# Two-layer transformer with differential, dilated and memory attention and routed experts

A Trainium2 kernel in raw Bass, and a series of changes to it. Each change is traced through the code, then its result is given.

The kernel runs as a chain of stages, most with their own SBUF and PSUM buffers and semaphores, and each engine's program is written out in a block. Projections split their fp32 operands into a high and a low F32R part and add three matmul products. `attention_stage` passes each unit through scores, maximum, exponential, transposes in `t_ps`, a copy to `eT` and the product with the values, with two slots for most buffers and counted semaphores between PE, ScalarE and VectorE. `Hidden` streams expert weights through two slots while `route_stage` and `gate_stage` run, and `expert_stage` then accumulates the gated experts in PSUM over all chunks. Within a block, order between engines comes from a `wait_ge` against a `then_inc` or a priming `sem_inc`.

## The inputs

The reference program's inputs, by name, type and shape:

~~~text
x: float32 [1, 512, 1024]
mem: float32 [1, 256, 1024]
norm_mix: float32 [2, 1024]
a_w_in: float32 [1, 1024, 2560]
a_lambda: float32 [1, 4, 64]
a_subln: float32 [1, 128]
b_w_in: float32 [1, 1024, 2560]
norm_mem: float32 [2, 1024]
w_mem_kv: float32 [2, 1024, 512]
w_out: float32 [2, 1024, 1024]
norm_ffn: float32 [2, 1024]
peer_wq: float32 [2, 1024, 2048]
peer_keys: float32 [2, 8, 2, 128, 128]
peer_u: float32 [2, 16384, 1024]
peer_v: float32 [2, 16384, 1024]
shared_norm: float32 [1024]
shared_w_kv: float32 [1024, 4608]
final_norm: float32 [1024]
~~~

## The kernel

This version passes the check below. Parts that the changes do not touch are left out, as marked.

~~~python
import math
from contextlib import ExitStack
import numpy as np
import concourse.bass as bass
from concourse import mybir
F32 = mybir.dt.float32
F32R = mybir.dt.float32r
BF16 = mybir.dt.bfloat16
U32 = mybir.dt.uint32
ALU = mybir.AluOpType
ACT = mybir.ActivationFunctionType
AX = mybir.AxisListType
ds = bass.ds
P = 128
D = 1024
S = 512
M = 256
HD = 64
KC = D // P
TT = S // P
MT = M // P
EPS = 1e-5
ROPE_DIMS = HD // 4
THETA = 500000.0
DIFF_HEADS = 6
MEM_HEADS = 4
DIL_HEADS = 12
DIL = 4
WINDOW0 = 128
DIL2 = 16
LAMBDA_INIT = 0.8 - 0.6 * math.exp(0.0)
SCALE = HD ** -0.5
NEG = -1e30
HEADS = 8
TOPK = 16
NK = 128
LOWEST = -3.4e38
HC = 2
CH = 2 * HC
NCH = NK // CH
TB = 32
NTB = S // TB
G_MIX0, G_MIX1, G_MEM0, G_MEM1, G_FFN0, G_FFN1, G_SHARED = range(7)
class Steps:
    def __init__(self, eng, sem):
        self.eng, self.sem, self.n, self.turn = eng, sem, 0, 0
# ... lines 47 to 49 left out
    def wait(self):
        self.eng.wait_ge(self.sem, self.turn + self.n)
# ... lines 52 to 54 left out
class Stage:
    def __init__(self, nc, name):
        self.nc, self.name, self.ctx, self.sems = nc, name, ExitStack(), []
    def sb(self, name, shape, dt=F32):
        return self.ctx.enter_context(self.nc.sbuf_tensor(f"{self.name}_{name}", shape, dt))
    def ps(self, name, shape, dt=F32):
        return self.ctx.enter_context(self.nc.psum_tensor(f"{self.name}_{name}", shape, dt))
    def sem(self, name):
        self.sems.append(self.nc.alloc_semaphore(f"{self.name}_{name}"))
        return self.sems[-1]
    def __enter__(self):
        return self
# ... lines 67 to 71 left out
def load_stage(nc, name, pairs):
    with Stage(nc, name) as st:
        loaded = [st.sem(f"loaded{n}") for n in range(len(pairs))]
        with nc.Block() as block:
            @block.sync
            def _(sp):
                for n, (dst, src) in enumerate(pairs):
                    sp.dma_start(dst, src).then_inc(loaded[n], 16)
                for sem in loaded:
                    sp.wait_ge(sem, 16)
def rstd_stage(nc, name, src, width, out):
    n_src = len(src)
    with Stage(nc, name) as st:
# ... lines 85 to 87 left out
        with nc.Block() as block:
            @block.vector
            def _(dve):
                for n in range(n_src):
                    if n:
                        dve.wait_ge(squared, n)
                    dve.tensor_tensor_reduce(junk[:, :], src[n], src[n], 1.0, 0.0, ALU.mult, ALU.add,
                                             ssq[:, n:n + 1]).then_inc(squared, 1)
                dve.wait_ge(squared, n_src)
                dve.tensor_scalar(ssq[:, :], ssq[:, :], 1.0 / width, EPS, ALU.mult, ALU.add).then_inc(meaned, 1)
                dve.wait_ge(rooted, 1)
                dve.reciprocal(out, ssq[:, :]).then_inc(done, 1)
                dve.wait_ge(done, 1)
            @block.scalar
            def _(act):
                act.wait_ge(meaned, 1)
                act.activation(ssq[:, :], ssq[:, :], ACT.Sqrt).then_inc(rooted, 1)
def turn_stage(nc, name, ident, parts, out, gain):
    out_hi, out_lo = out
    n_part = len(parts)
    with Stage(nc, name) as st:
# ... lines 109 to 111 left out
        rows_ready, turned, hi_ready, moved = [st.sem(s) for s in ("rows_ready", "turned", "hi_ready", "moved")]
        def moves(f):
            if parts[0][2](f) is None:
                return [(out_hi[:, f, 0:n_part * P], out_lo[:, f, 0:n_part * P], bank[:, f % 4, 0:n_part * P])]
            return [(p[2](f)[0], p[2](f)[1], bank[:, f % 4, n * P:(n + 1) * P]) for n, p in enumerate(parts)]
        with nc.Block() as block:
            @block.tensor
            def _(pe):
                for f in range(KC):
                    if f >= 4:
                        pe.wait_ge(moved, f - 3)
                    for n, (view, col, _) in enumerate(parts):
                        if rowscaled and f == 0:
                            pe.wait_ge(rows_ready, n + 1)
                        rows = scaled[:, n, f * P:(f + 1) * P] if rowscaled else view[:, f * P:(f + 1) * P]
                        last = pe.transpose(bank[:, f % 4, n * P:(n + 1) * P], rows, ident[:, :])
                    last.then_inc(turned, 1)
            @block.scalar
            def _(act):
                for f in range(KC):
                    act.wait_ge(turned, f + 1)
                    for hi, _, fr in moves(f):
                        last = act.activation(hi, fr, ACT.Copy, scale=1.0 if gain(f) is None else gain(f))
                    last.then_inc(hi_ready, 1)
            @block.vector
            def _(dve):
                if rowscaled:
                    for n, (view, col, _) in enumerate(parts):
                        dve.tensor_scalar(scaled[:, n, :], view, col, None, ALU.mult).then_inc(rows_ready, 1)
                for f in range(KC):
                    dve.wait_ge(hi_ready, f + 1)
                    for hi, lo, fr in moves(f):
                        last = dve.scalar_tensor_tensor(out=lo, in0=fr, scalar=1.0 if gain(f) is None else gain(f),
                                                        in1=hi.bitcast(F32), op0=ALU.mult, op1=ALU.subtract)
                    last.then_inc(moved, 1)
                dve.wait_ge(moved, KC)
def feature_proj_stage(nc, name, w_dram, first, n_tiles, h, cols, out, rope=None):
    turns = n_tiles // 2
    h_hi, h_lo = h
    with Stage(nc, name) as st:
# ... lines 152 to 158 left out
        if rope:
# ... lines 160 to 163 left out
            sin_ready, swapped, rot_done = [st.sem(s) for s in ("sin_ready", "swapped", "rot_done")]
        def flat(t, u):
            return t[:, u, :, :].rearrange("p k f -> p (k f)")
        with nc.Block() as block:
            @block.sync
            def _(sp):
                for u in range(2):
                    sp.dma_start(w[:, u, :, :], w_dram[first + u]).then_inc(w_loaded[u], 16)
                if turns > 1:
                    with sp.Fori(1, turns) as i:
                        for u in range(2):
                            sp.wait_ge(lo_ready, i * 2 + (u - 1))
                            sp.dma_start(w[:, u, :, :], w_dram[ds(i * 2 + (first + u), 1)]
                                         .rearrange("o p k f -> (o p) k f")).then_inc(w_loaded[u], 16)
            @block.scalar
            def _(act):
                with act.Fori(0, turns) as i:
                    for u in range(2):
                        act.wait_ge(w_loaded[u], i * 16 + 16)
                        act.wait_ge(summed, i * 2 + (u + 1))
                        act.activation(flat(w_hi, u), flat(w, u), ACT.Copy).then_inc(hi_ready, 1)
            @block.gpsimd
            def _(pool):
                with pool.Fori(0, turns) as i:
                    for u in range(2):
                        pool.wait_ge(hi_ready, i * 2 + (u + 1))
                        pool.tensor_tensor(flat(w_lo, u), flat(w, u), flat(w_hi, u).bitcast(F32),
                                           ALU.subtract).then_inc(lo_ready, 1)
            @block.tensor
            def _(pe):
                pe.sem_inc(summed, 2)
                def product(i, u):
                    pe.wait_ge(lo_ready, i * 2 + (u + 1))
                    pe.wait_ge(bank_free, i * 2 + (u + 1))
                    for k in range(KC):
# ... lines 199 to 234 left out
                def finish(i, u):
                    dve.wait_ge(swapped, i * 2 + (u + 1))
                    dve.wait_ge(bank_free, i * 2 + (u + 3))
                    dve.tensor_tensor(out[:, ds(i * 2 + u, 1), 0:cols].rearrange("p o c -> p (o c)"),
                                      rbank[:, u, 0:cols], tcos[:, u, 0:cols], ALU.add).then_inc(rot_done, 1)
# ... lines 240 to 256 left out
def token_proj_stage(nc, name, w_dram, first, n_chunks, cw, lhs, out, add=False):
    tiles = len(lhs)
    KS = 2
    NS = KC // KS
    with Stage(nc, name) as st:
# ... lines 262 to 269 left out
        with nc.Block() as block:
            @block.sync
            def _(sp):
                for c in range(n_chunks):
                    if c >= 2:
                        sp.wait_ge(lo_ready, (c - 1) * NS)
                    sp.dma_start(w[:, c % 2, :, :], w_dram[first + c]).then_inc(w_loaded[c % 2], 16)
            @block.scalar
            def _(act):
                for c in range(n_chunks):
                    act.wait_ge(w_loaded[c % 2], 16 * (c // 2 + 1))
                    if c >= 2:
                        act.wait_ge(summed, (c - 1) * tiles)
                    for s in range(NS):
                        act.activation(piece(w_hi, c, s), piece(w, c, s), ACT.Copy).then_inc(hi_ready, 1)
            @block.gpsimd
            def _(pool):
                for c in range(n_chunks):
                    for s in range(NS):
                        pool.wait_ge(hi_ready, c * NS + s + 1)
                        pool.tensor_tensor(piece(w_lo, c, s), piece(w, c, s), piece(w_hi, c, s).bitcast(F32),
                                           ALU.subtract).then_inc(lo_ready, 1)
            @block.tensor
            def _(pe):
                for c in range(n_chunks):
                    for t in range(tiles):
                        n = c * tiles + t
                        if n >= 4:
                            pe.wait_ge(moved, n - 3)
                        for k in range(KC):
                            if t == 0 and k % KS == 0:
                                pe.wait_ge(lo_ready, c * NS + k // KS + 1)
                            for s, (a, b) in enumerate(((0, w_hi), (0, w_lo), (1, w_hi))):
                                mm = pe.matmul(bank[:, n % 4, 0:cw], lhs[t](c, k, a), b[:, c % 2, k, :],
                                               start=(k == 0 and s == 0), stop=(k == KC - 1 and s == 2))
                        mm.then_inc(summed, 1)
            @block.vector
            def _(dve):
                for c in range(n_chunks):
                    for t in range(tiles):
                        n = c * tiles + t
                        dve.wait_ge(summed, n + 1)
                        to = out(t, c)
                        if add:
                            dve.tensor_tensor(to, bank[:, n % 4, 0:cw], to, ALU.add).then_inc(moved, 1)
                        else:
                            dve.tensor_copy(to, bank[:, n % 4, 0:cw]).then_inc(moved, 1)
def attention_stage(nc, name, ident, units, width, vw, neg_lam=None):
    diff = neg_lam is not None
    n_units = len(units)
    with Stage(nc, name) as st:
        e = st.sb("e", [P, 2, 2, 512])
        eT = st.sb("eT", [P, 2, 768 if not diff else 512])
        comb = st.sb("comb", [P, 2, 512]) if diff else None
        stat = st.sb("stat", [P, 2, 8])
        s_ps = st.ps("s_ps", [P, 2, 2, 512])
        t_ps = st.ps("t_ps", [P, 2, 512])
        o_ps = st.ps("o_ps", [P, 2, 512])
        scored, maxed, biased, exped, mixed, turned, t_moved, valued, o_moved, own = [
            st.sem(s) for s in ("scored", "maxed", "biased", "exped", "mixed", "turned", "t_moved",
                                "valued", "o_moved", "own")]
        def n_cols(n):
            return units[n][3] if diff else width
        def movers(n):
            w = len(units[n][1]) * P
            return 4 * P if split else w, w
        def turned_cols(lo, hi):
            return t_ps[:, :, :].rearrange("p a b -> p (a b)")[:, lo:hi]
        split = not diff and width > 4 * P
        moves = 2 if split else 1
        with nc.Block() as block:
            @block.tensor
            def _(pe):
                def scores(n):
                    if n >= 2:
                        pe.wait_ge(exped, n - 1)
                    for col, q, k, mask in units[n][0]:
                        b, c0, w = col // 512, col % 512, k.shape[-1]
                        to = s_ps[:, n % 2, b, c0:c0 + w]
                        mm = pe.matmul(to, q, k, start=True, stop=mask is None, skip_group_check=True)
                        if mask is not None:
                            m, off, idb = mask
                            mm = pe.matmul(s_ps[:, n % 2, b, c0 + off:c0 + off + m.shape[-1]], idb, m,
                                           start=False, stop=True, skip_group_check=True)
                    mm.then_inc(scored, 1)
                def values(n):
                    pe.wait_ge(mixed if diff else exped, n + 1)
                    if n >= 1:
                        pe.wait_ge(t_moved, moves * n)
                    blocks = units[n][1]
                    for b in range(len(blocks)):
                        fr = comb[:, n % 2, b * P:(b + 1) * P] if diff else \
                            e[:, n % 2, b // 4, (b % 4) * P:(b % 4 + 1) * P]
                        mm = pe.transpose(t_ps[:, b // 4, (b % 4) * P:(b % 4 + 1) * P], fr, ident[:, :])
                    mm.then_inc(turned, 1)
                def outputs(n):
                    pe.wait_ge(t_moved, moves * (n + 1))
                    if n >= 2:
                        pe.wait_ge(o_moved, n - 1)
                    blocks = units[n][1]
                    for b, v in enumerate(blocks):
                        mm = pe.matmul(o_ps[:, n % 2, 0:vw], eT[:, n % 2, b * P:(b + 1) * P], v,
                                       start=(b == 0), stop=(b == len(blocks) - 1))
                    mm.then_inc(valued, 1)
                scores(0)
                for n in range(n_units):
                    if n + 1 < n_units:
                        scores(n + 1)
                    if n:
                        outputs(n - 1)
                    values(n)
                outputs(n_units - 1)
            @block.scalar
            def _(act):
                def move_turned(n):
                    act.wait_ge(turned, n + 1)
                    if n >= 2:
                        act.wait_ge(valued, n - 1)
                    cut = movers(n)[0]
                    act.activation(eT[:, n % 2, 0:cut], turned_cols(0, cut), ACT.Copy).then_inc(t_moved, 1)
                for n in range(n_units):
                    act.wait_ge(biased, n + 1)
                    if n >= 2:
                        act.wait_ge(mixed if diff else turned, n - 1)
                    w = n_cols(n)
                    if diff:
                        for p in range(2):
                            ins = act.activation(e[:, n % 2, p, 0:w], s_ps[:, n % 2, p, 0:w], ACT.Exp,
                                                 bias=stat[:, n % 2, 2 + p:3 + p], scale=SCALE,
                                                 accum_out=stat[:, n % 2, 4 + p:5 + p])
                    else:
                        ins = act.activation(
                            e[:, n % 2, :, :].rearrange("p a b -> p (a b)")[:, 0:w],
                            s_ps[:, n % 2, :, :].rearrange("p a b -> p (a b)")[:, 0:w], ACT.Exp,
                            bias=stat[:, n % 2, 2:3], scale=SCALE, accum_out=stat[:, n % 2, 4:5])
                    ins.then_inc(exped, 1)
                    if n:
                        move_turned(n - 1)
                move_turned(n_units - 1)
            @block.vector
            def _(dve):
                step = Steps(dve, own)
                def move_turned(n):
                    dve.wait_ge(turned, n + 1)
                    if n >= 2:
                        dve.wait_ge(valued, n - 1)
                    cut, w = movers(n)
                    dve.tensor_copy(eT[:, n % 2, cut:w], turned_cols(cut, w)).then_inc(t_moved, 1)
                def finish(n):
                    dve.wait_ge(valued, n + 1)
                    dve.tensor_scalar(units[n][2], o_ps[:, n % 2, 0:vw], stat[:, n % 2, 6:7], None,
                                      ALU.mult).then_inc(o_moved, 1)
                for n in range(n_units):
                    w = n_cols(n)
                    dve.wait_ge(scored, n + 1)
                    if diff:
                        dve.tensor_reduce(stat[:, n % 2, 0:2], s_ps[:, n % 2, :, 0:w], AX.X, ALU.max).then_inc(maxed, 1)
                    else:
                        dve.tensor_reduce(stat[:, n % 2, 0:1],
                                          s_ps[:, n % 2, :, :].rearrange("p a b -> p (a b)")[:, 0:w],
                                          AX.X, ALU.max).then_inc(maxed, 1)
                    dve.wait_ge(maxed, n + 1)
                    k = 2 if diff else 1
                    if n >= 2:
                        dve.wait_ge(exped, n - 1)
                    dve.tensor_scalar(stat[:, n % 2, 2:2 + k], stat[:, n % 2, 0:k], -SCALE, None,
                                      ALU.mult).then_inc(biased, 1)
                    if n and split:
                        move_turned(n - 1)
                    if n >= 2:
                        finish(n - 2)
                        dve.wait_ge(o_moved, n - 1)
                    dve.wait_ge(exped, n + 1)
                    step(dve.reciprocal(stat[:, n % 2, 6:6 + k], stat[:, n % 2, 4:4 + k]))
                    if diff:
                        step(dve.scalar_tensor_tensor(out=stat[:, n % 2, 7:8], in0=stat[:, n % 2, 4:5],
                                                      scalar=neg_lam, in1=stat[:, n % 2, 7:8],
                                                      op0=ALU.mult, op1=ALU.mult))
                        if n >= 2:
                            dve.wait_ge(turned, n - 1)
                        dve.scalar_tensor_tensor(out=comb[:, n % 2, 0:w], in0=e[:, n % 2, 1, 0:w],
                                                 scalar=stat[:, n % 2, 7:8], in1=e[:, n % 2, 0, 0:w],
                                                 op0=ALU.mult, op1=ALU.add).then_inc(mixed, 1)
                if split:
                    move_turned(n_units - 1)
                for n in range(max(0, n_units - 2), n_units):
                    finish(n)
def lambda_stage(nc, lam_rows, neg_lam):
    with Stage(nc, "lam") as st:
        junk = st.sb("junk", [P, HD])
        dots = st.sb("dots", [P, 2])
        dotted, exped, own = st.sem("dotted"), st.sem("exped"), st.sem("own")
        with nc.Block() as block:
            @block.vector
            def _(dve):
                for n in range(2):
                    dve.tensor_tensor_reduce(junk[:, :], lam_rows[:, 2 * n * HD:(2 * n + 1) * HD],
                                             lam_rows[:, (2 * n + 1) * HD:(2 * n + 2) * HD], 1.0, 0.0,
                                             ALU.mult, ALU.add, dots[:, n:n + 1]).then_inc(dotted, 1)
                    dve.wait_ge(dotted, n + 1)
                dve.wait_ge(exped, 1)
                step = Steps(dve, own)
                step(dve.tensor_tensor(neg_lam, dots[:, 1:2], dots[:, 0:1], ALU.subtract))
                step(dve.tensor_scalar(neg_lam, neg_lam, -LAMBDA_INIT, None, ALU.add))
            @block.scalar
            def _(act):
                act.wait_ge(dotted, 2)
                act.activation(dots[:, :], dots[:, :], ACT.Exp).then_inc(exped, 1)
# ... lines 478 to 484 left out
            def _(dve):
                step = Steps(dve, own)
                view = o[:, :, 0:DIFF_HEADS * P]
                step(dve.tensor_tensor(sq[:, :, :], view, view, ALU.mult))
                for t in range(TT):
                    step.mark(dve.tensor_reduce(ss[:, t * DIFF_HEADS:(t + 1) * DIFF_HEADS],
                                                sq[:, t, :].rearrange("p (h c) -> p h c", c=P), AX.X, ALU.add))
                step(dve.tensor_scalar(gain_out, gain, 1.0 - LAMBDA_INIT, None, ALU.mult))
                dve.tensor_scalar(ss[:, :], ss[:, :], 1.0 / P, EPS, ALU.mult, ALU.add).then_inc(meaned, 1)
                dve.wait_ge(rooted, 1)
                step(dve.reciprocal(ss[:, :], ss[:, :]))
                for t in range(TT):
                    for h in range(DIFF_HEADS):
                        n = t * DIFF_HEADS + h
                        step.mark(dve.tensor_scalar(o[:, t, h * P:(h + 1) * P], o[:, t, h * P:(h + 1) * P],
                                                    ss[:, n:n + 1], None, ALU.mult))
                step.wait()
            @block.scalar
            def _(act):
                act.wait_ge(meaned, 1)
                act.activation(ss[:, :], ss[:, :], ACT.Sqrt).then_inc(rooted, 1)
class Hidden:
    def __init__(self, st, x_hi, x_lo, u_dram, h_dram, first):
        self.x_hi, self.x_lo, self.u_dram, self.h_dram, self.first = x_hi, x_lo, u_dram, h_dram, first
        self.raw = st.sb("u_raw", [P, 2, HC, KC, P])
        self.hi = st.sb("u_hi", [P, 2, HC, KC, P], F32R)
        self.lo = st.sb("u_lo", [P, 2, HC, KC, P], F32R)
        self.h_sb = st.sb("h_sb", [P, 2, HC, S])
        self.h_ps = st.ps("h_ps", [P, HC, 512])
        self.loaded = [st.sem(f"u_loaded{u}") for u in range(2)]
        self.stored = [st.sem(f"h_stored{u}") for u in range(2)]
        self.hi_ready, self.lo_ready, self.hidden, self.gelued = [
            st.sem(s) for s in ("hi_ready", "lo_ready", "hidden", "gelued")]
    def flat(self, t, u, b):
        return t[:, u, b, :, :].rearrange("p k i -> p (k i)")
    def load(self, sp, m, u, wait=True):
        if wait:
            sp.wait_ge(self.lo_ready, m * (2 * HC) + HC * (u - 1))
        sp.dma_start(self.raw[:, u, :, :, :], self.u_dram[ds(m * 2 + (self.first + u), 1)]
                     .rearrange("o p b k i -> (o p) b k i")).then_inc(self.loaded[u], 16)
    def store(self, sp, m, u):
        sp.wait_ge(self.gelued, m * (2 * HC) + HC * (u + 2))
        sp.dma_start(self.h_dram[ds(m + self.first // 2, 1), :, HC * u:HC * (u + 1), :]
                     .rearrange("o i b t -> (o i) b t"), self.h_sb[:, u, :, :]).then_inc(self.stored[u], 16)
    def stored_all(self, sp, chunks):
        for u in range(2):
            sp.wait_ge(self.stored[u], 16 * (chunks // 2 + 1))
    def prime_scalar(self, act):
        act.sem_inc(self.gelued, HC)
        for u in range(2):
            act.sem_inc(self.stored[u], 16)
    def split_hi(self, act, m, u):
        act.wait_ge(self.loaded[u], m * 16 + 16)
        act.wait_ge(self.hidden, m * (2 * HC) + HC * (u + 1))
        for b in range(HC):
            act.activation(self.flat(self.hi, u, b), self.flat(self.raw, u, b), ACT.Copy).then_inc(self.hi_ready, 1)
    def gelu(self, act, m, u, blocks=range(HC)):
        if blocks[0] == 0:
            act.wait_ge(self.stored[u], m * 16 + 16)
        for b in blocks:
            act.wait_ge(self.hidden, m * (2 * HC) + (HC * (u + 2) + b + 1))
            act.activation(self.h_sb[:, u, b, :], self.h_ps[:, b, :], ACT.Gelu).then_inc(self.gelued, 1)
    def split_lo(self, pool, m, u):
        for b in range(HC):
            pool.wait_ge(self.hi_ready, m * (2 * HC) + (HC * u + b + 1))
            pool.tensor_tensor(self.flat(self.lo, u, b), self.flat(self.raw, u, b),
                               self.flat(self.hi, u, b).bitcast(F32), ALU.subtract).then_inc(self.lo_ready, 1)
    def prime_tensor(self, pe):
        pe.sem_inc(self.hidden, 2 * HC)
    def product(self, pe, m, u, part, parts):
        steps = [(b, k, s) for b in range(HC) for k in range(KC) for s in range(3)]
        n = len(steps) // parts
        for at in range(part * n, (part + 1) * n):
            b, k, s = steps[at]
            if k == 0 and s == 0:
                pe.wait_ge(self.lo_ready, m * (2 * HC) + (HC * u + b + 1))
                pe.wait_ge(self.gelued, m * (2 * HC) + (HC * u + b + 1))
            w, mv = ((self.hi, self.x_hi), (self.lo, self.x_hi), (self.hi, self.x_lo))[s]
            last = k == KC - 1 and s == 2
            mm = pe.matmul(self.h_ps[:, b, :], w[:, u, b, k, :], mv[:, k, :], start=(k == 0 and s == 0), stop=last)
            if last:
                mm.then_inc(self.hidden, 1)
def route_stage(nc, name, ident, iota16, keysT, qT, routeT, experts):
    HP = 2 * HEADS
    PER = NK // HC // 2 // TT
    HM = PER // 2
    HK = HEADS * TOPK
    with Stage(nc, name) as st:
# ... lines 573 to 596 left out
        with nc.Block() as block:
            @block.sync
            def _(sp):
                def load_q(t):
                    sp.dma_start(q_tile[:, :, :], qT[:, :, ds(t * P, P)]).then_inc(q_loaded, 16)
                def turn(t, last):
                    for c in range(PER):
                        if c == 2 and not last:
                            sp.wait_ge(scored, t + 1)
                            load_q(t + 1)
                        if not last or c < PER - 2:
                            hid.load(sp, t * HM + (c // 2 + 1), c % 2)
                        hid.store(sp, t * HM + c // 2, c % 2)
                sp.dma_start(q_tile[:, :, :], qT[:, :, 0:P]).then_inc(q_loaded, 16)
                for u in range(2):
                    sp.dma_start(hid.raw[:, u, :, :, :], hid.u_dram[u]).then_inc(hid.loaded[u], 16)
                with sp.Fori(0, TT - 1) as t:
                    turn(t, False)
                turn(TT - 1, True)
                hid.stored_all(sp, PER * TT)
            @block.gpsimd
            def _(pool):
                with pool.Fori(0, TT * HM) as m:
                    for u in range(2):
                        hid.split_lo(pool, m, u)
            @block.tensor
            def _(pe):
                hid.prime_tensor(pe)
                with pe.Fori(0, TT) as t:
# ... lines 626 to 638 left out
                    pe.transpose(t_ps[:, 2 * P:3 * P], gate[:, :, :].rearrange("p h k -> p (h k)"),
                                 ident[:, :]).then_inc(turned, 1)
            @block.scalar
            def _(act):
# ... lines 643 to 663 left out
            def _(dve):
                dve.sem_inc(done, 1)
                step = Steps(dve, own)
                def settled():
                    step.wait()
                    dve.memset(idle[:, :], 0.0)
                def top16(n, val, at, src, left):
                    for r in range(n):
                        step.mark(dve.max(val[:, r, 0:8], src[:, r, :]))
# ... lines 673 to 683 left out
                with dve.Fori(0, TT) as t:
# ... lines 685 to 697 left out
                    dve.tensor_tensor(shifted[:, :, :], top[:, :, :],
                                      top[:, :, 0:1].broadcast_to([P, HEADS, TOPK]),
                                      ALU.subtract).then_inc(shift_done, 1)
                    flat = top_at[:, :, :].rearrange("p h k -> p (h k)")
                    step.mark(dve.tensor_scalar(pos[:, 0, :], flat, 4, None, ALU.logical_shift_right))
# ... lines 703 to 720 left out
                    assert step.n == steps, (step.n, steps)
                    dve.wait_ge(turned, t + 1)
                    dve.tensor_scalar(routeT[:, :, ds(t * P, P)],
                                      t_ps[:, 0:3 * P].rearrange("p (a b) -> p a b", b=P), 1.0, None,
                                      ALU.mult).then_inc(done, 1)
def gate_stage(nc, name, iota_row, routeT, g_dram, experts):
    BATCH = 8
    SLOTS = 2 * BATCH
    PARTS = TB // 4 // 2
    with Stage(nc, name) as st:
# ... lines 731 to 742 left out
        with nc.Block() as block:
# ... lines 744 to 765 left out
            @block.gpsimd
            def _(pool):
                with pool.Fori(0, NTB) as m:
                    for u in range(2):
                        hid.split_lo(pool, m, u)
            @block.tensor
            def _(pe):
                hid.prime_tensor(pe)
                pe.sem_inc(multiplied, SLOTS)
                with pe.Fori(0, NTB) as i:
                    for v in range(TB):
                        if v % 4 == 0:
                            q = v // 4
                            hid.product(pe, i, q // PARTS, q % PARTS, PARTS)
                            pe.wait_ge(moved, i * (TB // 4) + q + 1)
                        if v % BATCH == 0:
                            pe.wait_ge(hot, i * (TB // BATCH) + (v // BATCH + 1))
                        to = bank[:, q % 4, (v % 4) * NK:(v % 4 + 1) * NK]
                        pe.matmul(to, rows[:, v % SLOTS, :], cols_hi[:, v % SLOTS, :], start=True, stop=False)
                        pe.matmul(to, rows[:, v % SLOTS, :], cols_lo[:, v % SLOTS, :],
                                  start=False, stop=True).then_inc(multiplied, 1)
            @block.scalar
            def _(act):
# ... lines 789 to 792 left out
                def move(pair, b, q):
                    act.wait_ge(multiplied, pair * (2 * TB) + (b * TB + 4 * q + 4 + SLOTS))
                    act.activation(gbuf[b][:, :, 4 * q:4 * q + 4].rearrange("p j t -> p t j"),
                                   bank[:, q % 4, :].rearrange("p (t j) -> p t j", j=NK), ACT.Copy).then_inc(moved, 1)
                def block_of_tokens(pair, b, last):
                    act.wait_ge(stored[b], pair * 16 + 16)
# ... lines 799 to 813 left out
            def _(sp):
# ... lines 815 to 822 left out
                for u in range(2):
                    sp.dma_start(hid.raw[:, u, :, :, :], hid.u_dram[hid.first + u]).then_inc(hid.loaded[u], 16)
                with sp.Fori(0, NTB // 2 - 1) as pair:
                    for b in range(2):
# ... lines 827 to 832 left out
def expert_stage(nc, name, v_dram, h_dram, g_dram, x):
    HALF = D // 2
    with Stage(nc, name) as st:
# ... lines 836 to 844 left out
        v_hi_ready, v_lo_ready, weighted, w_hi_ready, w_lo_ready, valued, added = [
            st.sem(s) for s in ("v_hi_ready", "v_lo_ready", "weighted", "w_hi_ready", "w_lo_ready",
                                "valued", "added")]
        def flat(t, u):
            return t[:, u, :, :].rearrange("p b d -> p (b d)")
        with nc.Block() as block:
            @block.sync
            def _(sp):
                def load(m, u, wait):
                    if wait:
                        sp.wait_ge(w_lo_ready, m * 2 + (u - 1))
                    sp.dma_start(w_raw[:, u, :, :], h_dram[ds(m * 2 + u, 1)]
                                 .rearrange("o i b t -> (o i) b t")).then_inc(h_loaded[u], 16)
                    sp.dma_start(g_sb[:, u, :, :, :], g_dram[:, 0:NTB, ds((m * 2 + u) * CH, CH), :])\
                        .then_inc(g_loaded[u], 16)
                    if wait:
                        sp.wait_ge(v_lo_ready, m * (2 * CH) + (u - 1) * CH)
                    sp.dma_start(v_raw[:, u, :, :], v_dram[ds(m * 2 + u, 1)]
                                 .rearrange("o i b d -> (o i) b d")).then_inc(v_loaded[u], 16)
                for u in range(2):
                    load(0, u, False)
                with sp.Fori(1, NCH // 2) as m:
                    for u in range(2):
                        load(m, u, True)
            @block.scalar
            def _(act):
                with act.Fori(0, NCH // 2) as m:
                    for u in range(2):
                        act.wait_ge(valued, m * 2 + (u + 1))
                        act.wait_ge(weighted, m * 2 + (u + 1))
                        act.activation(flat(w_hi, u), flat(w_raw, u), ACT.Copy).then_inc(w_hi_ready, 1)
                        act.wait_ge(v_loaded[u], m * 16 + 16)
                        for b in range(CH):
                            act.activation(v_hi[:, u, b, :], v_raw[:, u, b, :], ACT.Copy).then_inc(v_hi_ready, 1)
            @block.gpsimd
            def _(pool):
                with pool.Fori(0, NCH // 2) as m:
                    for u in range(2):
                        for b in range(CH):
                            pool.wait_ge(v_hi_ready, m * (2 * CH) + (u * CH + b + 1))
                            pool.tensor_tensor(v_lo[:, u, b, :], v_raw[:, u, b, :], v_hi[:, u, b, :].bitcast(F32),
                                               ALU.subtract).then_inc(v_lo_ready, 1)
            @block.vector
            def _(dve):
                with dve.Fori(0, NCH // 2) as m:
                    for u in range(2):
                        dve.wait_ge(h_loaded[u], m * 16 + 16)
                        dve.wait_ge(g_loaded[u], m * 16 + 16)
                        h = w_raw[:, u, :, :].rearrange("p b (n t) -> p b n t", t=TB)
                        dve.tensor_tensor(h, h, g_sb[:, u, :, :, :].rearrange("p n b t -> p b n t"),
                                          ALU.mult).then_inc(weighted, 1)
                        dve.wait_ge(w_hi_ready, m * 2 + (u + 1))
                        dve.tensor_tensor(flat(w_lo, u), flat(w_raw, u), flat(w_hi, u).bitcast(F32),
                                          ALU.subtract).then_inc(w_lo_ready, 1)
                dve.wait_ge(valued, NCH + 2)
                for t in range(TT):
                    to = x[:, t, :]
                    dve.tensor_tensor(to, bank[:, t, :, :].rearrange("p a b -> p (a b)"), to,
                                      ALU.add).then_inc(added, 1)
                dve.wait_ge(added, TT)
            @block.tensor
            def _(pe):
                pe.sem_inc(valued, 2)
                def chunk(m, u, first=False, last=False):
                    pe.wait_ge(w_lo_ready, m * 2 + (u + 1))
                    for b in range(CH):
                        pe.wait_ge(v_lo_ready, m * (2 * CH) + (u * CH + b + 1))
                        for t in range(TT):
                            for s, (w, v) in enumerate(((w_hi, v_hi), (w_hi, v_lo), (w_lo, v_hi))):
                                for half in range(2):
                                    mm = pe.matmul(bank[:, t, half, :], w[:, u, b, t * P:(t + 1) * P],
                                                   v[:, u, b, half * HALF:(half + 1) * HALF],
                                                   start=first and b == 0 and s == 0,
                                                   stop=last and b == CH - 1 and s == 2)
                    mm.then_inc(valued, 1)
                chunk(0, 0, first=True)
                chunk(0, 1)
# ... lines 922 to 932 left out
            def _(dve):
                for t in range(TT):
                    dve.scalar_tensor_tensor(out=y[:, t, :], in0=x[:, t, :], scalar=rstd[:, t:t + 1],
                                             in1=gain_rows[:, :], op0=ALU.mult, op1=ALU.mult).then_inc(scaled, 1)
            @block.sync
            def _(sp):
                for t in range(TT):
                    sp.wait_ge(scaled, t + 1)
                    sp.dma_start(out[t * P:(t + 1) * P, :], y[:, t, :]).then_inc(stored[t], 16)
                for t in range(TT):
                    sp.wait_ge(stored[t], 16)
def trunk(nc, a, out):
    with ExitStack() as ctx:
        def sb(name, shape, dt=F32):
            return ctx.enter_context(nc.sbuf_tensor(name, shape, dt))
# ... lines 948 to 959 left out
        g_dram = nc.dram_tensor("gates", (P, NTB, NK + 2, TB), F32).ap()
        h_dram = nc.dram_tensor("hiddens", (NCH, P, CH, S), F32).ap()
        o_dram = nc.dram_tensor("mixed", (P, TT, DIL_HEADS * HD), F32).ap()
# ... lines 963 to 966 left out
                def _(dve):
                    for to, fr in pairs:
                        dve.tensor_copy(to, fr)
# ... lines 970 to 980 left out
        def pair(st, name, cols=S):
            return st.sb(name + "_hi", [P, KC, cols], F32R), st.sb(name + "_lo", [P, KC, cols], F32R)
        def x_to_h(name, which, h, again=False):
            if not again:
                rstd_stage(nc, name + "r", [x[:, t, :] for t in range(TT)], D, rstd[:, :])
            turn_stage(nc, name + "t", ident, [(x[:, t, :], rstd[:, t:t + 1], lambda f: None) for t in range(TT)],
                       h, lambda f: gains[:, which, f:f + 1])
        def token_tiles(h, n):
            return [lambda c, k, part, t=t: h[part][:, k, t * P:(t + 1) * P] for t in range(n)]
# ... lines 990 to 1013 left out
        def mix_out(layer, o, gain, strided):
            with Stage(nc, f"out{layer}") as st:
                oT = pair(st, "oT")
                def columns(t):
                    def at(f):
                        if not strided:
                            return None
# ... lines 1021 to 1027 left out
        def peer(layer):
            with Stage(nc, f"peer{layer}") as st:
# ... lines 1030 to 1033 left out
                with Stage(nc, f"rt{layer}") as st2:
                    qT = st2.sb("qT", [P, 2 * HEADS, S])
                    keysT = st2.sb("keysT", [P, 2 * HEADS, NK])
                    load_stage(nc, f"p{layer}l", [(keysT[:, :, :], a[f"keys{layer}"])])
                    feature_proj_stage(nc, f"p{layer}q", a[f"w_peer_q{layer}"], 0, 2 * HEADS, h, S, qT)
                    route_stage(nc, f"p{layer}r", ident, iota_row[:, 0:TOPK], keysT, qT, routeT, experts)
                gate_stage(nc, f"p{layer}g", iota_row, routeT, g_dram, experts)
            expert_stage(nc, f"p{layer}e", a[f"v{layer}"], h_dram, g_dram, x)
        with Stage(nc, "layer0") as st:
            o = st.sb("o", [P, TT, D])
            q_memT = st.sb("q_memT", [P, MT, S])
            NA = DIFF_HEADS
            with Stage(nc, "diff") as st2:
                qkT = st2.sb("qkT", [P, 2 * NA, S])
                qT, kT = qkT[:, 0:NA, :], qkT[:, NA:, :]
                v = st2.sb("v", [P, TT, NA * P])
                with Stage(nc, "a_in") as st3:
                    h = pair(st3, "h")
                    x_to_h("a0", G_MIX0, h)
                    feature_proj_stage(nc, "aqk", a["w_a_feat"], 0, 2 * NA, h, S, qkT, (cos, sin, swap))
                    feature_proj_stage(nc, "am", a["w_a_feat"], 2 * NA, MT, h, S, q_memT)
                    token_proj_stage(nc, "av", a["w_a_tok"], 0, 2, 384, token_tiles(h, TT),
                                     lambda t, c: v[:, t, c * 384:(c + 1) * 384])
                units = []
                for h in range(NA):
                    for t in range(TT):
                        n = (t + 1) * P
                        units.append((
                            [(512 * p, qT[p * HD:(p + 1) * HD, h, t * P:(t + 1) * P],
                              kT[p * HD:(p + 1) * HD, h, 0:n], (causal[:, :], t * P, ident_b[:, :]))
                             for p in range(2)],
                            [v[:, b, h * P:(h + 1) * P] for b in range(t + 1)],
# ... lines 1066 to 1071 left out
        with Stage(nc, "layer1") as st:
            q_memT = st.sb("q_memT", [P, MT, S])
            NT = 3 * DIL_HEADS * HD // P
# ... lines 1075 to 1125 left out
def shape_constants():
# ... lines 1127 to 1148 left out
    return {
        "c_ident": np.eye(P, dtype=f4),
        "c_iota": np.tile(np.arange(P, dtype=f4)[None, :], (P, 1)), "c_swap": swap, "c_cos": cos, "c_sin": sin,
# ... lines 1152 to 1183 left out
def kernel(**inputs):
# ... lines 1185 to 1188 left out
    args = {k: nc.dram_tensor("in_" + k, v.shape, mybir.dt.from_np(v.dtype), kind="ExternalInput").ap()
            for k, v in arrays.items()}
    out = nc.dram_tensor("out_0", (S, D), F32, kind="ExternalOutput").ap()
# ... lines 1192 to 1195 left out
~~~

## The check

Each version is built for the chip and then run in the instruction-level simulator with its race detector on. The run must end, and the outputs must be finite and agree with the reference within bounds. A version can fail by a data race (a PSUM bank conflict among them), a semaphore race, a deadlock, NaN or inf, wrong values, a read of memory that it has not written, or a refusal by the build. The simulator fills memory that was never written with NaN and refuses most reads of bytes that still belong to an earlier tile.

## Change 1, to the kernel above

~~~diff
--- before.py
+++ after.py
@@ -332,11 +332,11 @@
             return units[n][3] if diff else width
         def movers(n):
             w = len(units[n][1]) * P
-            return 4 * P if split else w, w
+            cut = w if diff else 4 * P if w > 4 * P else P
+            return cut, w
         def turned_cols(lo, hi):
             return t_ps[:, :, :].rearrange("p a b -> p (a b)")[:, lo:hi]
-        split = not diff and width > 4 * P
-        moves = 2 if split else 1
+        moves = 1 if diff else 2
         with nc.Block() as block:
             @block.tensor
             def _(pe):
@@ -434,7 +434,7 @@
                         dve.wait_ge(exped, n - 1)
                     dve.tensor_scalar(stat[:, n % 2, 2:2 + k], stat[:, n % 2, 0:k], -SCALE, None,
                                       ALU.mult).then_inc(biased, 1)
-                    if n and split:
+                    if n and not diff:
                         move_turned(n - 1)
                     if n >= 2:
                         finish(n - 2)
@@ -450,7 +450,7 @@
                         dve.scalar_tensor_tensor(out=comb[:, n % 2, 0:w], in0=e[:, n % 2, 1, 0:w],
                                                  scalar=stat[:, n % 2, 7:8], in1=e[:, n % 2, 0, 0:w],
                                                  op0=ALU.mult, op1=ALU.add).then_inc(mixed, 1)
-                if split:
+                if not diff:
                     move_turned(n_units - 1)
                 for n in range(max(0, n_units - 2), n_units):
                     finish(n)
~~~

The change makes every non-diff unit split its copy from `t_ps` to `eT` between ScalarE and VectorE, cutting at `P` when the unit has at most four blocks. Two things are to be checked: whether the two `move_turned` copies of a unit never access the same `t_ps` bank at the same time, and whether `movers` leaves VectorE a non-empty range from `cut` to `w` for every unit.

`t_ps` is `[P, 2, 512]` in F32, so each index of its middle axis is 2048 bytes per partition, one PSUM bank. For a non-diff unit with two blocks, `w` is 256 and `cut` is 128. ScalarE then reads columns 0 to 127 and VectorE columns 128 to 255, both in the first bank on all 128 partitions. Each copy of unit 0 waits only for `turned` at 1, a signal from PE. ScalarE's last wait on VectorE is `biased`, which the instruction in front of VectorE's copy increments. Nothing orders the two copies.

With two to four blocks the range from `P` to `w` holds 128 to 384 columns, and with five or six it starts at 512, in the second bank. VectorE's range is therefore not empty for two to four blocks, and that is what brings it into ScalarE's bank. The Trainium skill, page "PSUM — Partial Sum Buffer", states that two engines on one bank and quadrant at once collide, read against read and disjoint bytes included. The two copies of unit 0 are such a pair.

Verdict: it fails with a data race.

Result: the version failed with a data race.

~~~text
PsumBankConflict: PSUM bank conflict (core 0): Activation READ(m0a_t_ps) and the earlier DVE READ(m0a_t_ps) both use PSUM bank 4, partitions 0-31, and nothing orders them: the earlier instruction is DVE instruction #278 and engine Activation is only synchronized with DVE instructions through #277. Two engines may not access one 2048-byte PSUM bank within the same 32-partition quadrant at the same time, reads included and whether or not their bytes overlap (here partitions 0-127 on DVE and 0-127 on Activation): the bank is one single-ported RAM per partition and the hardware does not arbitrate. On trn2 the NEFF runs to completion and NRT reports TRAINIUM_NC_ERROR_TYPE_PSUM_COLLISION (NRT_EXEC_COMPLETED_WITH_ERR, code 1004), a colliding read can return corrupted data and a colliding Activation or DVE write is mostly dropped; measured for every pairing of a PE write, an Activation read or write and a DVE read or write in one block, clean across quadrants and across banks. Order the two with a semaphore wait, or put them on different banks. (neuron-cc's scheduler fences such pairs, in a pass concourse does not run; Tile serializes the accesses to each PSUM bank.)
[cut]
~~~

## Change 2, to the kernel above

~~~diff
--- before.py
+++ after.py
@@ -355,7 +355,7 @@
                 def values(n):
                     pe.wait_ge(mixed if diff else exped, n + 1)
                     if n >= 1:
-                        pe.wait_ge(t_moved, moves * n)
+                        pe.wait_ge(t_moved, n)
                     blocks = units[n][1]
                     for b in range(len(blocks)):
                         fr = comb[:, n % 2, b * P:(b + 1) * P] if diff else \
@@ -363,7 +363,7 @@
                         mm = pe.transpose(t_ps[:, b // 4, (b % 4) * P:(b % 4 + 1) * P], fr, ident[:, :])
                     mm.then_inc(turned, 1)
                 def outputs(n):
-                    pe.wait_ge(t_moved, moves * (n + 1))
+                    pe.wait_ge(t_moved, n + 1)
                     if n >= 2:
                         pe.wait_ge(o_moved, n - 1)
                     blocks = units[n][1]
@@ -385,8 +385,9 @@
                     act.wait_ge(turned, n + 1)
                     if n >= 2:
                         act.wait_ge(valued, n - 1)
-                    cut = movers(n)[0]
-                    act.activation(eT[:, n % 2, 0:cut], turned_cols(0, cut), ACT.Copy).then_inc(t_moved, 1)
+                    w = len(units[n][1]) * P
+                    act.activation(eT[:, n % 2, 0:w], t_ps[:, :, :].rearrange("p a b -> p (a b)")[:, 0:w],
+                                   ACT.Copy).then_inc(t_moved, 1)
                 for n in range(n_units):
                     act.wait_ge(biased, n + 1)
                     if n >= 2:
@@ -409,12 +410,6 @@
             @block.vector
             def _(dve):
                 step = Steps(dve, own)
-                def move_turned(n):
-                    dve.wait_ge(turned, n + 1)
-                    if n >= 2:
-                        dve.wait_ge(valued, n - 1)
-                    cut, w = movers(n)
-                    dve.tensor_copy(eT[:, n % 2, cut:w], turned_cols(cut, w)).then_inc(t_moved, 1)
                 def finish(n):
                     dve.wait_ge(valued, n + 1)
                     dve.tensor_scalar(units[n][2], o_ps[:, n % 2, 0:vw], stat[:, n % 2, 6:7], None,
@@ -434,8 +429,6 @@
                         dve.wait_ge(exped, n - 1)
                     dve.tensor_scalar(stat[:, n % 2, 2:2 + k], stat[:, n % 2, 0:k], -SCALE, None,
                                       ALU.mult).then_inc(biased, 1)
-                    if n and split:
-                        move_turned(n - 1)
                     if n >= 2:
                         finish(n - 2)
                         dve.wait_ge(o_moved, n - 1)
@@ -450,8 +443,6 @@
                         dve.scalar_tensor_tensor(out=comb[:, n % 2, 0:w], in0=e[:, n % 2, 1, 0:w],
                                                  scalar=stat[:, n % 2, 7:8], in1=e[:, n % 2, 0, 0:w],
                                                  op0=ALU.mult, op1=ALU.add).then_inc(mixed, 1)
-                if split:
-                    move_turned(n_units - 1)
                 for n in range(max(0, n_units - 2), n_units):
                     finish(n)
 def lambda_stage(nc, lam_rows, neg_lam):
@@ -515,11 +506,12 @@
         self.stored = [st.sem(f"h_stored{u}") for u in range(2)]
         self.hi_ready, self.lo_ready, self.hidden, self.gelued = [
             st.sem(s) for s in ("hi_ready", "lo_ready", "hidden", "gelued")]
-    def flat(self, t, u, b):
-        return t[:, u, b, :, :].rearrange("p k i -> p (k i)")
+    def flat(self, t, u):
+        return t[:, u, :, :, :].rearrange("p b k i -> p (b k i)")
     def load(self, sp, m, u, wait=True):
         if wait:
-            sp.wait_ge(self.lo_ready, m * (2 * HC) + HC * (u - 1))
+            sp.wait_ge(self.hi_ready, m * 2 + (u - 1))
+            sp.wait_ge(self.lo_ready, m * 2 + (u - 1))
         sp.dma_start(self.raw[:, u, :, :, :], self.u_dram[ds(m * 2 + (self.first + u), 1)]
                      .rearrange("o p b k i -> (o p) b k i")).then_inc(self.loaded[u], 16)
     def store(self, sp, m, u):
@@ -536,8 +528,7 @@
     def split_hi(self, act, m, u):
         act.wait_ge(self.loaded[u], m * 16 + 16)
         act.wait_ge(self.hidden, m * (2 * HC) + HC * (u + 1))
-        for b in range(HC):
-            act.activation(self.flat(self.hi, u, b), self.flat(self.raw, u, b), ACT.Copy).then_inc(self.hi_ready, 1)
+        act.activation(self.flat(self.hi, u), self.flat(self.raw, u), ACT.Copy).then_inc(self.hi_ready, 1)
     def gelu(self, act, m, u, blocks=range(HC)):
         if blocks[0] == 0:
             act.wait_ge(self.stored[u], m * 16 + 16)
@@ -545,10 +536,9 @@
             act.wait_ge(self.hidden, m * (2 * HC) + (HC * (u + 2) + b + 1))
             act.activation(self.h_sb[:, u, b, :], self.h_ps[:, b, :], ACT.Gelu).then_inc(self.gelued, 1)
     def split_lo(self, pool, m, u):
-        for b in range(HC):
-            pool.wait_ge(self.hi_ready, m * (2 * HC) + (HC * u + b + 1))
-            pool.tensor_tensor(self.flat(self.lo, u, b), self.flat(self.raw, u, b),
-                               self.flat(self.hi, u, b).bitcast(F32), ALU.subtract).then_inc(self.lo_ready, 1)
+        pool.wait_ge(self.hi_ready, m * 2 + (u + 1))
+        pool.tensor_tensor(self.flat(self.lo, u), self.flat(self.raw, u), self.flat(self.hi, u).bitcast(F32),
+                           ALU.subtract).then_inc(self.lo_ready, 1)
     def prime_tensor(self, pe):
         pe.sem_inc(self.hidden, 2 * HC)
     def product(self, pe, m, u, part, parts):
@@ -556,8 +546,9 @@
         n = len(steps) // parts
         for at in range(part * n, (part + 1) * n):
             b, k, s = steps[at]
+            if at == 0:
+                pe.wait_ge(self.lo_ready, m * 2 + (u + 1))
             if k == 0 and s == 0:
-                pe.wait_ge(self.lo_ready, m * (2 * HC) + (HC * u + b + 1))
                 pe.wait_ge(self.gelued, m * (2 * HC) + (HC * u + b + 1))
             w, mv = ((self.hi, self.x_hi), (self.lo, self.x_hi), (self.hi, self.x_lo))[s]
             last = k == KC - 1 and s == 2
@@ -871,11 +862,11 @@
                 with act.Fori(0, NCH // 2) as m:
                     for u in range(2):
                         act.wait_ge(valued, m * 2 + (u + 1))
-                        act.wait_ge(weighted, m * 2 + (u + 1))
-                        act.activation(flat(w_hi, u), flat(w_raw, u), ACT.Copy).then_inc(w_hi_ready, 1)
                         act.wait_ge(v_loaded[u], m * 16 + 16)
                         for b in range(CH):
                             act.activation(v_hi[:, u, b, :], v_raw[:, u, b, :], ACT.Copy).then_inc(v_hi_ready, 1)
+                        act.wait_ge(weighted, m * 2 + (u + 1))
+                        act.activation(flat(w_hi, u), flat(w_raw, u), ACT.Copy).then_inc(w_hi_ready, 1)
             @block.gpsimd
             def _(pool):
                 with pool.Fori(0, NCH // 2) as m:
~~~

The change gives `eT` copies to ScalarE alone, merges each `Hidden` hi/lo split into one instruction per `u`, and moves `w_hi` after `v_hi` in `expert_stage`. Two things are to be checked: whether every `hi_ready` and `lo_ready` wait in `load`, `split_lo` and `product` matches one increment per `u`, and whether the new `v_loaded`, `weighted` order closes no cycle of waits.

`split_hi` now issues one activation, so `hi_ready` stands at `m * 2 + (u + 1)` after `(m, u)`. `split_lo` waits for that count and brings `lo_ready` to the same number. `product` waits for it when `at == 0`, so both blocks of `lo`, and of the `hi` that Pool read, are written; later parts stand behind that wait on PE. `load` refills `raw` after `m * 2 + (u - 1)`, the count left by `(m - 1, u)`. Block 0 now waits for block 1 as well, but no wait on PE stood between the two splits.

In `expert_stage`, `valued` still precedes both ScalarE writes. The `v_raw` load for `(m, u)` needs `w_lo_ready` at `m * 2 + (u - 1)` and `v_lo_ready` at `m * (2 * CH) + (u - 1) * CH`, both counts of `(m - 1, u)`, whose `w_hi` and `v_hi` stand earlier in ScalarE's queue. `weighted` needs two loads and VectorE's preceding chunk. Neither wait leads to `w_hi` of `(m, u)`, so no circle closes.

Each attention unit adds one to `t_moved`, matching `n` and `n + 1`.

Verdict: it passes the check.

Result: the version passed the check.

## Change 3, on top of change 2

~~~diff
--- before.py
+++ after.py
@@ -330,13 +330,6 @@
                                 "valued", "o_moved", "own")]
         def n_cols(n):
             return units[n][3] if diff else width
-        def movers(n):
-            w = len(units[n][1]) * P
-            return 4 * P if split else w, w
-        def turned_cols(lo, hi):
-            return t_ps[:, :, :].rearrange("p a b -> p (a b)")[:, lo:hi]
-        split = not diff and width > 4 * P
-        moves = 2 if split else 1
         with nc.Block() as block:
             @block.tensor
             def _(pe):
@@ -1035,13 +1028,14 @@
             q_memT = st.sb("q_memT", [P, MT, S])
             NA = DIFF_HEADS
             with Stage(nc, "diff") as st2:
-                qkT = st2.sb("qkT", [P, 2 * NA, S])
-                qT, kT = qkT[:, 0:NA, :], qkT[:, NA:, :]
+                qT = st2.sb("qT", [P, NA, S])
+                kT = st2.sb("kT", [P, NA, S])
                 v = st2.sb("v", [P, TT, NA * P])
                 with Stage(nc, "a_in") as st3:
                     h = pair(st3, "h")
                     x_to_h("a0", G_MIX0, h)
-                    feature_proj_stage(nc, "aqk", a["w_a_feat"], 0, 2 * NA, h, S, qkT, (cos, sin, swap))
+                    feature_proj_stage(nc, "aq", a["w_a_feat"], 0, NA, h, S, qT, (cos, sin, swap))
+                    feature_proj_stage(nc, "ak", a["w_a_feat"], NA, NA, h, S, kT, (cos, sin, swap))
                     feature_proj_stage(nc, "am", a["w_a_feat"], 2 * NA, MT, h, S, q_memT)
                     token_proj_stage(nc, "av", a["w_a_tok"], 0, 2, 384, token_tiles(h, TT),
                                      lambda t, c: v[:, t, c * 384:(c + 1) * 384])
~~~

The change deletes `movers`, `turned_cols`, `split` and `moves` from `attention_stage`, and replaces `qkT` and its projection with separate `qT` and `kT` buffers filled by two `feature_proj_stage` calls. Two things are to be checked: whether no remaining line of `attention_stage` uses a deleted name, and whether the `ak` call, with `first` at `NA`, fills every `kT` tile from the intended weight tiles.

In the version it starts from, `values` waits for `t_moved` at `n` and `outputs` at `n + 1`, neither through `moves`. ScalarE's `move_turned` computes `w = len(units[n][1]) * P` itself and flattens `t_ps` in place. VectorE has no `move_turned` and no `split` guard there. `n_cols`, which both unit loops call, stays. No printed line of the stage needs a deleted name.

The `ak` call has `first` and `n_tiles` equal to 6, so `turns` is 3. The opening DMAs fetch `w_dram[first + u]`, tiles 6 and 7, and `sp.Fori(1, turns)` fetches `i * 2 + (first + u)`, tiles 8 to 11. `finish` writes `out[:, ds(i * 2 + u, 1), 0:cols]`, which has no `first`, so the results land in tiles 0 to 5 of `kT`. The attention units index `kT` with `h` from 0 to 5, so head `h` gets weight tile `6 + h`, as the slice `qkT[:, NA:, :]` gave it. The `aq` call pairs tiles 0 to 5 with `qT`. Two buffers of 12288 bytes per partition replace one of 24576.

Verdict: it passes the check.

Result: the version passed the check.

## Change 4, to the kernel above

~~~diff
--- before.py
+++ after.py
@@ -434,8 +434,6 @@
                         dve.wait_ge(exped, n - 1)
                     dve.tensor_scalar(stat[:, n % 2, 2:2 + k], stat[:, n % 2, 0:k], -SCALE, None,
                                       ALU.mult).then_inc(biased, 1)
-                    if n and split:
-                        move_turned(n - 1)
                     if n >= 2:
                         finish(n - 2)
                         dve.wait_ge(o_moved, n - 1)
~~~

The change removes VectorE's `move_turned(n - 1)` call from the unit loop of `attention_stage`, leaving its call after the loop. Two things are to be checked: whether `t_moved` still reaches `moves * n` and `moves * (n + 1)` for each wait in `values` and `outputs`, and whether `eT` columns from `cut` to `w` are written for every unit before `outputs` reads them.

In a stage where `split` is true, `moves` is 2, and a unit's two increments of `t_moved` come from ScalarE's copy and VectorE's copy. With the loop call gone, VectorE copies only the last unit, after its loop. During the loop each unit adds one.

PE runs `scores(0)`, `scores(1)`, `values(0)`, `scores(2)` and then `outputs(0)`, which waits for `t_moved` at `moves * (n + 1)`, that is 2. ScalarE's `move_turned(0)` has raised it to 1. ScalarE's next increment is `move_turned(1)`, which waits for `turned` at 2. That comes from `values(1)`, behind `outputs(0)` on PE. PE waits for ScalarE and ScalarE for PE. VectorE cannot help: at `n` of 2 it raises `biased` to 3 and then calls `finish(0)`, which waits for `valued` at 1, again from `outputs(0)`, so the call after its loop is never reached.

Columns `cut` to `w` of `eT` are also unwritten for every unit but the last. That fault is not met, because the wait in `outputs(0)` stands before its read of `eT`.

Verdict: it deadlocks.

Result: the version deadlocked.

~~~text
DeadlockException: Deadlock detected!
simulate(): machine quiescent with 31 timeline(s) still parked — deadlock:
  Core 0: PE waits for ACT, ACT waits for PE.
  The program has branches, so an instruction said to be still to come may never run.
  Core 0: PE is stuck at I-8360 (Matmult, kernel.py:371): ba_t_moved (Sem106) is 1 and must be >= 2. ACT I-9444 (Activation, kernel.py:389) would add 1, but ACT is stuck at it; 47 more instructions would add to it.
  Core 0: ACT is stuck at I-9444 (Activation, kernel.py:3
~~~

## Change 5, to the kernel above

~~~diff
--- before.py
+++ after.py
@@ -355,7 +355,7 @@
                 def values(n):
                     pe.wait_ge(mixed if diff else exped, n + 1)
                     if n >= 1:
-                        pe.wait_ge(t_moved, moves * n)
+                        pe.wait_ge(t_moved, n)
                     blocks = units[n][1]
                     for b in range(len(blocks)):
                         fr = comb[:, n % 2, b * P:(b + 1) * P] if diff else \
@@ -363,7 +363,7 @@
                         mm = pe.transpose(t_ps[:, b // 4, (b % 4) * P:(b % 4 + 1) * P], fr, ident[:, :])
                     mm.then_inc(turned, 1)
                 def outputs(n):
-                    pe.wait_ge(t_moved, moves * (n + 1))
+                    pe.wait_ge(t_moved, n + 1)
                     if n >= 2:
                         pe.wait_ge(o_moved, n - 1)
                     blocks = units[n][1]
~~~

The change lowers the `t_moved` waits in `values` and `outputs` from `moves * n` and `moves * (n + 1)` to `n` and `n + 1`. Two things are to be checked: whether a count of `n` implies that all reads of `t_ps` for earlier units have finished, and whether a count of `n + 1` implies that all `eT` columns of unit `n` are written.

With `split` true, ScalarE copies columns 0 to 511 and VectorE columns 512 to `w`, and each copy adds one to `t_moved`, two per unit. `values(1)` now waits for 1 before its transposes overwrite `t_ps`. One copy of unit 0 supplies that count, so the other engine can still be reading its bank. The count does not imply that the reads have finished.

On PE, however, `outputs(0)` comes before `values(1)`: in the iteration with `n` of 1 the order is `scores(2)`, `outputs(0)`, `values(1)`. `outputs(0)` waits for `t_moved` at `n + 1`, that is 1. Both copies wait for the same `turned` at 1 and neither waits for the other, so either can make the first increment. If VectorE's comes first, the wait passes with columns 0 to 511 of `eT` still unwritten, and the first matmul reads columns 0 to 127. If ScalarE's comes first, the blocks from column 512 are unguarded. The wait does not name one producer, and the race in `outputs(0)` is met first.

In a stage without the split, one copy makes one increment, which both counts match.

Verdict: it fails with a semaphore race.

Result: the version failed with a semaphore race.

~~~text
SemaphoreRace: PE (I-8360) waits for semaphore $106 ba_t_moved >= 1, which can be met by DVE (I-9732) (incremented it to 1) and also by Activation (I-9439) (incremented it to 2): on hardware the wait may pass after either.
~~~
